# A change to a kernel

A Trainium2 kernel in raw Bass. Each change is traced through the code before it is run; then its result is given, and at the end why.

## The inputs

From the reference program:

~~~python
D_MODEL = 1024
BATCH = 1
SEQ = 1024
DEPTH = 1
RET_HEADS = 4
RET_DK = 128
RET_DV = 256
RET_CHUNK = 128
RET_QK = RET_HEADS * RET_DK
RET_V = RET_HEADS * RET_DV
ROPE_BASE = 10000.0
CONV_WIDTH = 1024
CONV_K = 3
IN_SPLITS = (RET_QK, RET_QK, RET_V, RET_V, CONV_WIDTH, CONV_WIDTH, CONV_WIDTH, D_MODEL, D_MODEL)
IN_WIDTH = 2 * RET_QK + 2 * RET_V + 3 * CONV_WIDTH + 2 * D_MODEL
PEER_HEADS = 8
PEER_NKEYS = 128
PEER_NEXPERTS = PEER_NKEYS * PEER_NKEYS
PEER_QDIM = 256
PEER_HALF = PEER_QDIM // 2
PEER_TOPK = 16
PEER_TOK_BLOCK = 128
PLE_DIM = 256
EPS = 1e-6
kernel_name = "hybrid_retention_shortconv_peer_block"
_drawn_inputs = setup_inputs
def setup_inputs(seed: int = 0) -> dict:
    key = jax.random.key(seed)
    ks = jax.random.split(key, 24)
    f32 = jnp.float32
    nrm = lambda k, shape, scale: jax.random.normal(k, shape, f32) * scale
    return {
        "x": nrm(ks[0], (BATCH, SEQ, D_MODEL), 1.0),
        "p": nrm(ks[1], (DEPTH, BATCH, SEQ, PLE_DIM), 1.0),
        "g_mix": 1.0 + nrm(ks[2], (DEPTH, D_MODEL), 0.01),
        "w_in": nrm(ks[3], (DEPTH, D_MODEL, IN_WIDTH), D_MODEL ** -0.5),
        "conv_w": nrm(ks[4], (DEPTH, CONV_K, CONV_WIDTH), CONV_K ** -0.5),
        "conv_b": nrm(ks[5], (DEPTH, CONV_WIDTH), 0.01),
        "w_ret_up": nrm(ks[6], (DEPTH, RET_V, D_MODEL), RET_V ** -0.5),
        "w_conv_up": nrm(ks[7], (DEPTH, CONV_WIDTH, D_MODEL), CONV_WIDTH ** -0.5),
        "w_out": nrm(ks[8], (DEPTH, D_MODEL, D_MODEL), D_MODEL ** -0.5),
        "g_ffn": 1.0 + nrm(ks[9], (DEPTH, D_MODEL), 0.01),
        "w_peer_q": nrm(ks[10], (DEPTH, D_MODEL, PEER_HEADS * PEER_QDIM), D_MODEL ** -0.5),
        "peer_k1": nrm(ks[11], (DEPTH, PEER_HEADS, PEER_NKEYS, PEER_HALF), PEER_HALF ** -0.5),
        "peer_k2": nrm(ks[12], (DEPTH, PEER_HEADS, PEER_NKEYS, PEER_HALF), PEER_HALF ** -0.5),
        "peer_u": nrm(ks[13], (DEPTH, PEER_NEXPERTS, D_MODEL), D_MODEL ** -0.5),
        "peer_v": nrm(ks[14], (DEPTH, PEER_NEXPERTS, D_MODEL), 0.5),
        "g_ple": 1.0 + nrm(ks[15], (DEPTH, D_MODEL), 0.01),
        "w_ple_proj": nrm(ks[16], (DEPTH, PLE_DIM, D_MODEL), PLE_DIM ** -0.5),
        "w_ple_gate": nrm(ks[17], (DEPTH, D_MODEL, D_MODEL), D_MODEL ** -0.5),
        "g_final": 1.0 + nrm(ks[18], (D_MODEL,), 0.01),
    }
def setup_inputs(seed=0):
    import zlib
    import numpy as np
    out = dict(_drawn_inputs(seed))
    spreads = {}
    factors = {'conv_b': 3.753, 'g_ffn': 2.716, 'g_ple': 8.0, 'g_final': 5.812}
    for name, (base, spread) in spreads.items():
        noise = np.random.default_rng([zlib.crc32(name.encode()), seed]).standard_normal(out[name].shape)
        drawn = base * np.exp(spread * noise) if base else spread * noise
        out[name] = __import__('jax').numpy.asarray(drawn.astype(out[name].dtype))
    for name, factor in factors.items():
        out[name] = (out[name] * factor).astype(out[name].dtype)
    return out
~~~

## The kernel

This version passes the check below. Parts that the changes do not touch are left out, as marked.

~~~python
import collections
from contextlib import ExitStack
import numpy as np
import concourse.bass as bass
from concourse import mybir
F32 = mybir.dt.float32
F32R = mybir.dt.float32r
BF16 = mybir.dt.bfloat16
U32 = mybir.dt.uint32
ALU = mybir.AluOpType
ACT = mybir.ActivationFunctionType
AX_X = mybir.AxisListType.X
P = 128
D = 1024
T = 1024
DC = D // P
HALF = 512
HEADS, DK, DV = 4, 128, 256
CHUNK = 128
# ... lines 20 to 23 left out
EPS = 1e-6
ROOT = 0.5 ** (2 / 3)
ROOT_V = 2.0 ** (2 / 3)
# ... lines 27 to 44 left out
NS = 3
TS = NS * P
TDN = T - TS
# ... lines 48 to 62 left out
WIDTH = (TS, TDN)
START = (0, TS)
CHUNKS = (TS // CHUNK, TDN // CHUNK)
# ... lines 66 to 70 left out
STAT_TURN = 2
# ... lines 72 to 112 left out
def row_homes():
    homes, before, turn, last, used = [], [], [], {}, collections.Counter()
# ... lines 115 to 121 left out
        last[home] = k
# ... lines 123 to 130 left out
class Scratch:
    def __init__(self, uses, filled, before):
        self.uses, self.filled0, self.before = uses, filled, before
    def at(self, name):
        return [n for n, _ in self.uses].index(name)
    def slot(self, name):
# ... lines 137 to 142 left out
    def drained(self, name):
        return self.free(name) + 1
# ... lines 145 to 157 left out
class Steps:
# ... lines 159 to 163 left out
    def then(self, ins):
        self.mark(ins)
        self.eng.wait_ge(self.sem, self.n)
# ... lines 167 to 174 left out
def build(nc, x_t, p_t, stream, u_rows, v_rows, key_t, gains, conv_c, rope, head_c, shape_c, out_t,
          score_d, act_d, gate_d, res_d):
    with ExitStack() as ctx:
# ... lines 178 to 200 left out
        ones_d = lay("ones_d", [P, P], F32)
        ones_v = lay("ones_v", [P, P], F32)
        gain = lay("gain", [P, 4, DC], F32)
        convc = lay("convc", [P, DC, 4], F32)
        eps_t = lay("eps_t", [P, 1], F32)
        eps_v = lay("eps_v", [P, 1], F32)
# ... lines 207 to 215 left out
        for ps in range(2):
# ... lines 217 to 223 left out
        res = lay("res", [P, DC, T], F32)
        hot = nc.alloc_sbuf_tensor_at("hot", [P, DC, T], F32, offset=res0)
        nt0, rowb, sg, pbuf, z = [], [], [], [], []
# ... lines 227 to 235 left out
        sqb = [r[:, 0:2, :] for r in rowb]
        nt1 = [r[:, 2, :] for r in rowb]
        nt2 = [r[:, 3, :] for r in rowb]
# ... lines 239 to 243 left out
        for ps in range(2):
# ... lines 245 to 334 left out
        main = [psum("main0"), psum("main1")]
        scr = [psum("scr0"), psum("scr1")]
        acc, h_ps = scr[0], scr[1]
        def cols(t, ps):
            return t[:, 0:TS] if ps == 0 else t[:, :].rearrange("p (a n) -> p a n", a=2)[:, :, 0:HD]
        def alike(ap, ps):
            return ap if ps == 0 else ap.rearrange("p (a n) -> p a n", a=2)
        def res_row(c, ps):
            if ps == 2:
                return res[:, c, :]
            at = slice(START[ps], START[ps] + WIDTH[ps])
            return res[:, c, at] if isinstance(c, int) else res[:, bass.ds(c, 1), at].rearrange("p a t -> p (a t)")
# ... lines 347 to 349 left out
                return hot[:, 4 * at:4 * at + 4, 0:2 * P].rearrange("p t (a n) -> p a t n", a=2)
            home = hot[:, :, 2 * P:3 * P] if at == 2 else oh[:, :, :]
            return home.rearrange("p (a t) n -> p a t n", a=2)
        def hot_key(i, which, t):
# ... lines 354 to 359 stand in the diff
        hi_made = sem("hi_made")
        tile_split = sem("tile_split")
        tile_done = sem("tile_done")
        main_drained = [sem("main_drained0"), sem("main_drained1")]
        scr_filled = sem("scr_filled")
        scr_drained = [sem("scr_drained0"), sem("scr_drained1")]
        consts_in = sem("consts_in")
        rope_in = [sem("rope_in0"), sem("rope_in1")]
        stat_filled = sem("stat_filled")
        stat_drained = sem("stat_drained")
        x_in = [[sem(f"x_in{ps}_{c}") for c in range(DC)] for ps in range(2)]
        ones_set = sem("ones_set")
        sq_done = sem("sq_done")
        sq_added = sem("sq_added")
        std_done = sem("std_done")
        row_made = sem("row_made")
# ... lines 376 to 387 left out
        gstd_done = sem("gstd_done")
# ... lines 389 to 435 left out
        out_ready = sem("out_ready")
# ... lines 437 to 441 left out
        def _(sp):
# ... lines 443 to 445 left out
            def load_x(ps):
                for c in range(DC):
                    sp.dma_start(res[:, c, START[ps]:START[ps] + WIDTH[ps]],
                                 x_t[c * P:(c + 1) * P, START[ps]:START[ps] + WIDTH[ps]]).then_inc(x_in[ps][c], 16)
# ... lines 450 to 506 left out
        def _(pool):
# ... lines 508 to 563 left out
            for tile in range(2 * S1, 2 * B_PAIR):
# ... lines 565 to 573 left out
                if 0 <= first < PRE:
                    pool.wait_ge(v_hi_made, first + 1)
                    pool.tensor_tensor(v_tile(v_lo, first), v_raw[:, first, :], v_tile(v_hi, first).bitcast(F32),
                                       ALU.subtract).then_inc(v_split, 1)
# ... lines 578 to 582 left out
            for n in range(NE):
                if n == PRE:
                    pool.wait_ge(dot_done, A_DOTS)
                if n >= PRE:
                    pool.wait_ge(v_hi_made, n + 1)
                    pool.tensor_tensor(v_tile(v_lo, n), raw[:, n % 2, :], v_tile(v_hi, n).bitcast(F32),
                                       ALU.subtract).then_inc(v_split, 1)
# ... lines 590 to 615 left out
        def _(pe):
            def tile_mm(tile, use, s, rhs_hi, rhs_lo, ready=None, norm=None, amid=None, parts=FULL):
                pe.wait_ge(tile_split, tile + 1)
                pe.wait_ge(main_drained[s], use + 1)
                for c in range(DC):
                    if ready is not None:
                        pe.wait_ge(row_lo, ready + c + 1)
                    if norm is not None:
                        pe.wait_ge(norm_lo[c % 2], 4 * norm + c // 2 + 1)
                    if amid is not None and c == DC // 2:
                        amid()
                    for wt, rows in ((w_hi, rhs_hi), (w_hi, rhs_lo), (w_lo, rhs_hi)):
                        for dst, src, n in parts:
                            last = pe.matmul(main[s][:, dst:dst + n],
                                             wt[:, s, c * P:(c + 1) * P],
                                             rows[:, c, src:src + n],
                                             start=(c == 0 and wt is w_hi and rows is rhs_hi),
                                             stop=(c == DC - 1 and wt is w_lo))
                last.then_inc(tile_done, 1)
# ... lines 635 to 650 stand in the diff
            pe.sem_inc(gates_filled, 2)
            pe.sem_inc(b_filled, 8)
            pe.sem_inc(b_drained, 2)
            def out_part(m, h, ps, e):
                slot = fill(m, f"o{e}")
                for n in range(CHUNKS[ps]):
                    dst = slot[:, n * CHUNK:(n + 1) * CHUNK]
                    crossed = n > 0 or ps == 1
                    last = pe.matmul(dst, vtok[ps][:, n, e * P:(e + 1) * P], sdec[ps][:, n, :],
                                     start=True, stop=not crossed)
                    if crossed:
                        before = state[ps][:, n - 1, e * P:(e + 1) * P] if n else carry[:, h - 1, e * P:(e + 1) * P]
                        last = pe.matmul(dst, before, qT[ps][:, n * CHUNK:(n + 1) * CHUNK], start=False, stop=True)
                last.then_inc(scr_filled, 1)
            def to_tokens(m, ps, name, src):
                slot = fill(m, name)
                for n in range(CHUNKS[ps]):
                    last = pe.transpose(slot[:, n * P:(n + 1) * P], src[:, n * P:(n + 1) * P], ident[:, :])
                last.then_inc(scr_filled, 1)
            def head(h, ps, first=False):
                m = retention_scratch(h, ps)
                tile, use, heads = 2 * S1 * ps + 6 * h, S1 * ps + 3 * h, HEADS * ps + h
                at, hi, lo = PARTS[ps], a_hi[ps], a_lo[ps]
                tile_mm(tile, use, 0, hi, lo, norm=2 * ps if first else None, parts=at)
                if not first:
                    pe.wait_ge(states_ready, heads)
                    pe.wait_ge(scr_drained[0], m.free("o0"))
# ... lines 678 to 682 left out
                if not first:
                    pe.wait_ge(ysum_ready, heads)
                    column_mean(m, "mean", ones_v, nt2[ps], WIDTH[ps])
                pe.wait_ge(kq_ready, 2 * heads + 1)
                to_tokens(m, ps, "kT", kT[ps])
                pe.wait_ge(kq_ready, 2 * heads + 2)
                slot = fill(m, "scores")
# ... lines 690 to 694 left out
                if not first:
                    pe.wait_ge(ysqsum_ready, heads)
# ... lines 697 to 703 left out
                pe.wait_ge(scr_drained[1], m.drained("v1"))
                slot = fill(m, "kv")
# ... lines 706 to 709 left out
            def key_scores(h, s, ps):
                m = query_scratch(h, ps)
                pe.wait_ge(main_drained[s], S1 * ps + Q_PAIR + h + 2)
                slot = fill(m, f"s{s}")
# ... lines 714 to 724 left out
            def mixers(ps):
# ... lines 726 to 757 left out
                with pe.Fori(1, DC) as n:
                    of_a(base + M2_PAIR + n, 0)
                    of_mix(base + M2_PAIR + n, 1)
                with pe.Fori(0, DC // 2) as i:
# ... lines 762 to 772 stand in the diff
            for c in range(DC):
                pe.wait_ge(row_made, DC + c + 1)
                for t, slot in enumerate((scr[0], scr[1], main[0])):
                    last = pe.transpose(slot[:, c * P:(c + 1) * P], rowb[0][:, c % 4, t * P:(t + 1) * P], ident[:, :])
# ... lines 777 to 782 left out
            norm_mean(2, 1, 0)
            with pe.Fori(STAT_TURN + 1, PH) as h:
                queries(h, 0)
            key_scores(PH - 1, 1, 0)
# ... lines 787 to 793 stand in the diff
            with pe.Fori(1, PH) as h:
                queries(h, 1)
            key_scores(PH - 1, 1, 1)
            def quarter(m, half, first=None):
                for w in range(2):
# ... lines 799 to 802 left out
                    for k in range(4):
                        last = pe.matmul(scr[1][:, w * HALF + k * P:w * HALF + (k + 1) * P],
                                         hot_key(half + w, 1, k), hot_key(half + w, 0, k), start=True, stop=True)
                    last.then_inc(gates_filled, 1)
            def select(j):
                pe.wait_ge(picked_ready, j + 1)
                pe.wait_ge(gates_drained, 32 * j + 2)
                for k in range(3):
                    last = pe.transpose(scr[1][:, k * P:(k + 1) * P], picked[:, k, :], ident[:, :])
# ... lines 812 to 814 left out
            pe.wait_ge(scr_drained[1], query_scratch(PH - 1, 1).drained("s1"))
# ... lines 816 to 838 left out
            def group(b, u, turns, last_turn=None):
                for dt in range(DC):
# ... lines 841 to 844 left out
                    slot = main[(dt + turns) % 2]
# ... lines 846 to 898 left out
            def out_mean(half):
                pe.wait_ge(sq_added, DC * (6 + half))
                at = half * HALF
                pe.matmul(scr[half][:, 0:HALF], ones_d[:, :], nt2[2][:, at:at + HALF], start=True, stop=True) \
                    .then_inc(stat_filled, 1)
            ple_part(0)
            norm_mean(4, 2, 0)
            for n in range(1, DC):
                ple_part(n)
            for t in range(2 * DC):
                half, n = divmod(t, DC)
                tile_mm(F_TILE + t, F_MAIN + t // 2, t % 2, b_hi, b_lo, norm=4 + half if n == 0 else None,
                        parts=((0, half * HALF, HALF),))
# ... lines 912 to 915 left out
        def _(act):
            def square(norm, c, ps, src):
                i = DC * norm + c
                if i > 1:
                    act.wait_ge(sq_added, i - 1)
                act.activation(sqb[ps][:, c % 2, :], src, ACT.Square).then_inc(sq_done, 1)
            def rough_rstd(ps, slot, done, eps, scale):
                act.activation(nt0[ps][:, :], slot[:, 0:(TS, TDN, T)[ps]], ACT.Abs_reciprocal_sqrt, bias=eps[:, 0:1],
                               scale=scale).then_inc(done, 1)
            def norm_std(norm, ps, slot):
                act.wait_ge(stat_filled, norm + 1)
                rough_rstd(ps, scr[slot], std_done, eps_t, -1.0 / ROOT)
            def hi_rows(dst, norm, ps):
                for c in range(DC):
                    act.wait_ge(row_made, norm * DC + c + 1)
                    act.copy(dst[:, c, :], rowb[ps][:, c % 4, :]).then_inc(row_hi, 1)
            def high_half(tile, pair, s):
                act.wait_ge(raw_in[s], 16 * pair + 16)
# ... lines 934 to 937 left out
            act.sem_inc(act_st[0], 16)
            act.sem_inc(act_st[1], 16)
            act.sem_inc(gate_st[0], 16)
            act.sem_inc(gate_st[1], 16)
            act.sem_inc(score_st[0], 16)
            act.sem_inc(score_st[1], 16)
# ... lines 944 to 957 left out
            def head(h, ps, first=False, last=False):
                m = retention_scratch(h, ps)
                tile, heads, w = 2 * S1 * ps + 6 * h, HEADS * ps + h, WIDTH[ps]
                if not first:
                    for e in range(2):
                        act.wait_ge(scr_filled, m.filled(f"o{e}"))
                        act.wait_ge(ret_ready, 2 * heads - 1)
                        act.copy(y[ps][:, e, :], scr[e][:, 0:w]).then_inc(scr_drained[e], 1)
                if last:
                    ret_hi(range(0, 3), ps)
                if not last:
                    if not first:
                        act.wait_ge(states_ready, heads)
                        load_head(head_c[bass.ds(h, 1)].rearrange("a p n -> p (a n)"))
                    act.wait_ge(tile_done, tile + 3)
                    act.copy(alike(vrow[ps][:, :], ps), cols(main[0], ps)).then_inc(main_drained[0], 1)
                if not first:
                    for e in range(2):
                        act.wait_ge(centered, 2 * heads - 1 + e)
                        act.activation(sqb[ps][:, e, :], y[ps][:, e, :], ACT.Square).then_inc(ysq_ready, 1)
                if last:
                    ret_hi(range(3, 4), ps)
                if not last:
                    act.wait_ge(scr_filled, m.filled("kT"))
                    act.wait_ge(headc_in, 32 * heads + 32)
                    act.activation(ktok[ps][:, :, :].rearrange("p n k -> p (n k)"), scr[1][:, 0:w], ACT.Copy,
                                   scale=headz[:, 0:1]).then_inc(scr_drained[1], 1)
                if not first:
                    act.wait_ge(scr_filled, m.filled("var"))
                    rough_rstd(ps, scr[1], gstd_done, eps_v, -(D // DV) / ROOT_V)
                if not last:
                    act.wait_ge(scr_filled, m.filled("v0"))
                    act.copy(vtok[ps][:, :, 0:P], scr[0][:, 0:w].rearrange("p (n k) -> p n k", n=CHUNKS[ps])) \
                        .then_inc(scr_drained[0], 1)
                    act.wait_ge(tile_done, tile + 4)
                    act.copy(alike(vrow[ps][:, :], ps), cols(main[1], ps)).then_inc(main_drained[1], 1)
                    act.wait_ge(scr_filled, m.filled("v1"))
                    act.copy(vtok[ps][:, :, P:DV], scr[1][:, 0:w].rearrange("p (n k) -> p n k", n=CHUNKS[ps])) \
                        .then_inc(scr_drained[1], 1)
                    act.wait_ge(tile_done, tile + 5)
                    if not first:
                        act.wait_ge(ret_ready, 2 * heads + 1)
                    act.activation(alike(g[ps][:, 0, :], ps), cols(main[0], ps), ACT.Sigmoid).then_inc(sig_ready, 1)
                    act.wait_ge(tile_done, tile + 6)
                    act.activation(alike(g[ps][:, 1, :], ps), cols(main[1], ps), ACT.Sigmoid).then_inc(sig_ready, 1)
            def mixers(ps, after_heads):
# ... lines 1004 to 1019 left out
                done = 3 * DC * ps
# ... lines 1021 to 1034 left out
                with act.Fori(0, DC // 2) as i:
                    for k in range(2):
                        pair = base + C_PAIR + 3 * i + (3 * k) // 2
                        act.wait_ge(tile_done, 2 * pair + k + 1)
                        act.wait_ge(merged_done, done + DC + 2 * i + k + 1)
                        act.copy(alike(sg[ps][:, :], ps), cols(main[k], ps)).then_inc(main_drained[k], 1)
# ... lines 1041 to 1050 left out
                for c in range(DC):
                    act.wait_ge(merged_done, done + 2 * DC + c + 2)
# ... lines 1053 to 1057 left out
                norm = 1 + 2 * ps
                with act.Fori(0, DC // 2) as i:
                    for s in range(2):
# ... lines 1061 to 1063 left out
                        act.wait_ge(sq_added, DC * norm + 2 * i + s - 1)
                        act.activation(sqb[ps][:, s, :], res_row(2 * i + s, ps), ACT.Square).then_inc(sq_done, 1)
# ... lines 1066 to 1068 left out
            def query(h, s, ps):
                act.wait_ge(tile_done, 2 * (S1 * ps + Q_PAIR + h) + s + 1)
                act.copy(alike(qrow[ps][:, s, :], ps), cols(main[s], ps)).then_inc(main_drained[s], 1)
# ... lines 1072 to 1075 left out
            for cs in (slice(0, 2), slice(2, DC)):
                act.dma_start(kept[:, cs, :], res[:, cs, 0:TS]).then_inc(res_st[cs.start // 2], 16)
# ... lines 1078 to 1097 left out
            for h in range(1, PH):
# ... lines 1099 to 1102 left out
                turn = 4 * (h - STAT_TURN - 2)
# ... lines 1104 to 1214 left out
            for e in range(NE):
# ... lines 1216 to 1227 left out
                if 0 <= j < ND:
                    if k in QUARTERS:
                        gates_out(16 * j + QUARTERS.index(k))
                    if k + 1 in QUARTERS:
                        q = QUARTERS.index(k + 1)
                        weigh_hots(16 * j + q)
                        if 16 * j + q == swap_at:
                            act.wait_ge(dot_done, 2 * P)
                            act.copy(scr[0][:, :], atok[2][:, :]).then_inc(atok_in, 1)
# ... lines 1237 to 1264 left out
            act.dma_start(res[:, :, 0:TS], kept).then_inc(res_in, 16)
# ... lines 1266 to 1292 left out
            def ple_out(n):
# ... lines 1294 to 1297 left out
                    act.wait_ge(ple_filled, n - n // 4 + 1)
                act.copy(ple[:, n, :], main[s][:, :]).then_inc(main_drained[s], 1)
            act.wait_ge(b_drained, turn_item(2) + 3)
            for c in range(DC):
                act.wait_ge(b_drained, item(DC * (NGRP - 1) + c) + 3)
                square(4, c, 2, res[:, c, :])
            def row_std(half):
                n0 = nt0[2][:, half * HALF:(half + 1) * HALF]
                act.activation(n0, scr[0][:, half * HALF:(half + 1) * HALF], ACT.Abs_reciprocal_sqrt,
                               bias=eps_t[:, 0:1], scale=-1.0 / ROOT).then_inc(std_done, 1)
            def row_of_b(k):
                half, c = divmod(k, DC)
                at = slice(half * HALF, (half + 1) * HALF)
                act.wait_ge(row_made, 4 * DC + k + 1)
                act.copy(b_hi[:, c, at], rowb[2][:, c % 4, at]).then_inc(row_hi, 1)
            ple_out(0)
            act.wait_ge(stat_filled, 5)
            row_std(0)
            row_std(1)
            for n in range(1, 4):
                ple_out(n)
            for k in range(DC):
                row_of_b(k)
                if k % 2:
                    ple_out(4 + k // 2)
            def out_std(half):
                at = slice(half * HALF, (half + 1) * HALF)
                n0 = nt0[2][:, at]
                act.wait_ge(stat_filled, 6 + half)
                act.activation(n0, scr[half][:, 0:HALF], ACT.Abs_reciprocal_sqrt, bias=eps_t[:, 0:1],
                               scale=-1.0 / ROOT).then_inc(std_done, 1)
            for t in range(2 * DC):
                half, n = divmod(t, DC)
                at, s = slice(half * HALF, (half + 1) * HALF), t % 2
                act.wait_ge(tile_done, F_TILE + t + 1)
                act.wait_ge(f_added, t + 1)
                act.activation(fg[:, s, 0:HALF], main[s][:, 0:HALF], ACT.Sigmoid).then_inc(main_drained[s], 1)
                act.wait_ge(f_added, t + 3)
                act.wait_ge(sq_added, 5 * DC + t - 1)
                act.activation(sqb[2][:, s, 0:HALF], res[:, n, at], ACT.Square).then_inc(sq_done, 1)
# ... lines 1338 to 1344 left out
        def _(dve):
            steps = Steps(dve, dve_step)
            def add_square(norm, c, ps):
                i = DC * norm + c
                dve.wait_ge(sq_done, i + 1)
                if c == 0:
                    dve.tensor_copy(nt2[ps][:, :], sqb[ps][:, 0, :]).then_inc(sq_added, 1)
# ... lines 1352 to 1367 stand in the diff
                        dve.wait_ge(norm_lo[c % 2], 4 * norm + c // 2 - 1)
# ... lines 1369 to 1375 stand in the diff
                    if c + 2 < DC:
                        row(c + 2)
                    dve.wait_ge(row_hi, first + c + 1)
                    dve.tensor_tensor(dst_lo[:, c, :], rowb[ps][:, c % 4, :], dst_hi[:, c, :].bitcast(F32),
                                      ALU.subtract).then_inc(norm_lo[0], 1)
# ... lines 1381 to 1383 left out
                dve.wait_ge(norm_lo[0], 4 * norm + 4)
                dve.wait_ge(norm_lo[1], 4 * norm + 4)
            dve.memset(ones_d[:, :], -1.0 / D).then_inc(ones_set, 1)
            dve.memset(ones_v[:, :], 1.0 / DV).then_inc(ones_set, 1)
            dve.memset(eps_v[:, :], EPS / ROOT_V)
            dve.memset(eps_t[:, :], EPS / ROOT).then_inc(ones_set, 1)
            dve.sem_inc(ret_ready, 1)
# ... lines 1391 to 1397 stand in the diff
            norm_rows(0, 0, 0, 0, a_lo[0], a_hi[0])
            def settled():
                dve.wait_ge(dve_step, steps.n)
            def rank(src, v, rest, pairs, pairs_left, index, value):
                settled()
                for s in range(2):
                    steps.mark(dve.max(v[:, s, 0:8], src[s]))
                yield
                settled()
                for s in range(2):
                    steps.mark(dve.max_index(index(s, 0), v[:, s, 0:8], src[s]))
                    steps.mark(dve.match_replace(rest[:, s, :], v[:, s, 0:8], src[s], LOWEST))
# ... lines 1410 to 1450 left out
            def pick_begin(values, sums):
# ... lines 1452 to 1455 left out
                dve.sem_inc(tops_ready, 1)
# ... lines 1457 to 1466 left out
            def pick_key(ix, at, same, dst, which, between=lambda: None):
                heads = ix.shape[1]
# ... lines 1469 to 1503 left out
            def dot(left_to_do=1):
                for _ in range(left_to_do):
# ... lines 1506 to 1529 left out
                    else:
                        dve.wait_ge(dot_done, k)
                        dve.scalar_tensor_tensor(acc[:, :], got[:, :], s_dot[:, t, n:n + 1], acc[:, :],
                                                 ALU.mult, ALU.add).then_inc(dot_done, 1)
            def dot_until(k):
                dot(max(0, k - at_dot[0]))
            def weigh_sparse(t):
                dve.wait_ge(s_gelu, t + 1)
                steps.then(dve.tensor_tensor(s_dot[:, t, :], s_dot[:, t, :], s_gate[:, t, :], ALU.mult))
                dve.sem_inc(s_ready, 1)
            def rotary(ps, dst, s):
# ... lines 1541 to 1543 left out
                dve.tensor_copy(w[64:128], cols(main[s], ps)[0:64]).then_inc(main_drained[s], 1)
            def rotary_end(ps, dst):
                steps.then(dve.tensor_tensor(swapped[ps][:, :], swapped[ps][:, :], sin[ps][:, :], ALU.mult))
                dve.tensor_tensor(dst[:, :], dst[:, :], swapped[ps][:, :], ALU.add).then_inc(kq_ready, 1)
# ... lines 1548 to 1552 left out
            def head(h, ps, first=False, last=False):
                m = retention_scratch(h, ps)
                heads, n_ch, w = HEADS * ps + h, CHUNKS[ps], WIDTH[ps]
                tile, use = 2 * S1 * ps + 6 * h, S1 * ps + 3 * h
                if not last:
                    for s, dst in ((0, kT[ps]), (1, qT[ps])):
# ... lines 1559 to 1561 left out
                        if not (first and s == 0):
                            dve.wait_ge(kq_ready, 2 * heads + s)
# ... lines 1564 to 1569 left out
                if not first:
                    for e in range(2):
                        dve.wait_ge(scr_drained[e], m.drained(f"o{e}"))
                    dve.tensor_tensor(nt2[ps][:, :], y[ps][:, 0, :], y[ps][:, 1, :], ALU.add).then_inc(ysum_ready, 1)
                    dve.wait_ge(scr_filled, m.filled("mean"))
# ... lines 1575 to 1577 left out
                    dve.wait_ge(centered, 2 * heads)
                    dve.sem_inc(scr_drained[0], 1)
                if last:
                    lo_of(ps, DC, mix_lo[ps], mix_hi[ps], range(0, 1))
                if not last:
                    dve.wait_ge(scr_filled, m.filled("scores"))
                    dve.wait_ge(headc_in, 32 * heads + 32)
                    dve.tensor_tensor(sdec[ps][:, :, :], scr[0][:, 0:w].rearrange("p (n i) -> p n i", n=n_ch),
                                      headc[:, 0:CHUNK].unsqueeze(1).to_broadcast([P, n_ch, CHUNK]),
                                      ALU.mult).then_inc(scr_drained[0], 1)
                    q3 = qT[ps][:, :].rearrange("p (n i) -> p n i", n=n_ch)
                    dve.wait_ge(kq_ready, 2 * heads + 2)
                    dve.tensor_tensor(q3, q3, xi.unsqueeze(1).to_broadcast([P, n_ch, CHUNK]), ALU.mult) \
                        .then_inc(qxi_ready, 1)
                    if ps:
                        rank_some(10 if first else 5)
                if not first:
                    dve.wait_ge(ysq_ready, 2 * heads)
                    dve.tensor_tensor(nt2[ps][:, :], sqb[ps][:, 0, :], sqb[ps][:, 1, :], ALU.add) \
# ... lines 1597 to 1603 stand in the diff
                    for e in range(2):
                        dve.tensor_tensor(res_row(2 * (h - 1) + e, ps), y[ps][:, e, :], g[ps][:, e, :], ALU.mult) \
                            .then_inc(ret_ready, 1)
                if not last:
                    for e in range(2):
                        if ps:
                            rank_some((15, 8)[e] if first else (10, 10)[e] if h < HEADS - 1 else (10, 0)[e])
                        dve.wait_ge(sig_ready, 2 * heads + e + 1)
                        dve.tensor_tensor(alike(g[ps][:, e, :], ps), alike(g[ps][:, e, :], ps), cols(main[e], ps),
                                          ALU.mult).then_inc(main_drained[e], 1)
                    dve.wait_ge(scr_filled, m.filled("kv"))
                    for n in range(3 + ps):
                        kv = scr[0][:, n * DV:(n + 1) * DV]
                        held = row_of(carry, h)
                        dst = held if ps == 0 and n == 2 else state[ps][:, n, :]
                        if n == 0 and ps == 0:
                            ins = dve.tensor_copy(dst, kv)
                        else:
                            ins = dve.scalar_tensor_tensor(dst, state[ps][:, n - 1, :] if n else held, headz[:, 1:2],
                                                           kv, ALU.mult, ALU.add)
                        if n == 2 + ps:
                            ins.then_inc(scr_drained[0], 1)
                            dve.wait_ge(scr_drained[0], m.drained("kv"))
                            dve.sem_inc(states_ready, 1)
# ... lines 1628 to 1631 left out
            def mixers(ps, spare):
# ... lines 1633 to 1646 left out
                def gated(n):
# ... lines 1648 to 1651 left out
                    dve.tensor_tensor(alike(res_row(n, ps), ps), cols(main[1], ps), alike(sg[ps][:, :], ps),
                                      ALU.mult).then_inc(main_drained[1], 1)
                    dve.wait_ge(main_drained[1], pair + 2)
                    dve.sem_inc(merged_done, 1)
                    spare(2 * (M1_PAIR + n) + 1)
                def conv(i):
                    for k in range(2):
# ... lines 1659 to 1671 left out
                        dve.tensor_tensor(alike(pb[:, 2:WIDTH[ps] + 2], ps), cols(main[s_ch], ps),
                                          alike(sg[ps][:, :], ps), ALU.mult).then_inc(main_drained[s_ch], 1)
                        dve.wait_ge(main_drained[s_ch], pair_ch + 2)
                        dve.sem_inc(merged_done, 1)
# ... lines 1676 to 1689 left out
                        dve.sem_inc(z_ready, 1)
                        dve.wait_ge(z_hi, DC * ps + j + 1)
                        dve.tensor_tensor(row_of(mix_lo[ps], j), zs[:, :], row_of(mix_hi[ps], j).bitcast(F32),
                                          ALU.subtract).then_inc(z_used, 1)
                        spare(2 * C_PAIR + 6 * i + 3 * k + 2)
                def merge(n):
# ... lines 1696 to 1701 left out
                    dve.tensor_tensor(alike(sg[ps][:, :], ps), cols(main[1], ps), alike(sg[ps][:, :], ps), ALU.mult) \
                        .then_inc(main_drained[1], 1)
                    dve.wait_ge(main_drained[1], pair + 2)
                    steps.then(dve.tensor_tensor(r, r, sg[ps][:, :], ALU.add))
                    dve.sem_inc(merged_done, 1)
                    if not isinstance(n, int) or n < DC - 1:
                        spare(2 * (M2_PAIR + n) + 1)
                def add_out(i):
                    norm = 1 + 2 * ps
                    for s in range(2):
                        r = res_row(2 * i + s, ps)
                        at = DC * norm + 2 * i + s
                        dve.wait_ge(x_in[ps][2 * i + s], 32)
# ... lines 1715 to 1723 stand in the diff
                    with dve.Fori(0, DC) as n:
                        gated(n)
                    dve.memset(pbuf[0][:, 0:2], 0.0).then_inc(ones_set, 1)
                    dve.wait_ge(ones_set, 4)
# ... lines 1728 to 1756 left out
                norm = 1 + 2 * ps
# ... lines 1758 to 1768 left out
            def rank_first(h):
                m = query_scratch(h, 1)
                dve.wait_ge(scr_drained[1], m.drained("s1"))
                for part, _ in enumerate(rank((stage[:, 0, 0:P], stage[:, 1, 0:P]), v16, left, cand, candl,
                                              lambda a, at: sel_ix[:, h, a * TOPK + at:a * TOPK + at + 8],
                                              lambda at: sel_v[:, h, at:at + 8])):
                    if part == 2:
                        settled()
                        dve.sem_inc(head_ranked, 1)
# ... lines 1778 to 1792 left out
            def unpack(j):
# ... lines 1794 to 1798 left out
                dve.sem_inc(sel_drained, 1)
# ... lines 1800 to 1862 left out
            def weigh(b, k):
# ... lines 1864 to 1868 left out
                dve.tensor_tensor(h3, h3, gate_in[half][:, :, k % HG, :], ALU.mult).then_inc(h32_ready, 1)
# ... lines 1870 to 1874 left out
            def drain(step):
                r = res[:, step % DC, TS:T].rearrange("p (a t) -> p a t", a=2)
                dve.wait_ge(b_filled, 8 + item(step) + 1)
                dve.tensor_tensor(r, main[item(step) % 2][:, :].rearrange("p (a t) -> p a t", a=2)[:, :, 0:HD], r,
                                  ALU.add).then_inc(b_drained, 1)
# ... lines 1880 to 1903 left out
            def p_low(c):
                dve.wait_ge(row_hi, 8 * DC + c + 1)
                dve.tensor_tensor(p_lo[:, c, :], p_raw[:, c, :], p_hi[:, c, :].bitcast(F32), ALU.subtract) \
# ... lines 1907 to 1915 left out
                    for c in range(6 - 3 * to_come, 9 - 3 * to_come):
                        add_square(4, c, 2)
            for c in range(6, DC):
# ... lines 1919 to 1936 stand in the diff
                dve.tensor_tensor(b_lo[:, c, at], rowb[2][:, c % 4, at], b_hi[:, c, at].bitcast(F32),
                                  ALU.subtract).then_inc(norm_lo[0], 1)
            half_rstd(4, 0, scr[0][:, 0:HALF])
# ... lines 1940 to 1947 left out
            half_rstd(4, 1, scr[0][:, HALF:2 * HALF])
            for q in norm_lo:
                dve.wait_ge(q, 4 * 5)
# ... lines 1951 to 1958 stand in the diff
                dve.wait_ge(main_drained[s], F_MAIN + t // 2 + 2)
                steps.then(dve.tensor_tensor(fg[:, s, 0:HALF], fg[:, s, 0:HALF], ple[:, n, at], ALU.mult))
                dve.tensor_tensor(res[:, n, at], res[:, n, at], fg[:, s, 0:HALF], ALU.add).then_inc(f_added, 1)
                dve.wait_ge(sq_done, 5 * DC + t + 1)
                dve.wait_ge(sq_added, 5 * DC + t)
                dve.tensor_tensor(nt2[2][:, at], nt2[2][:, at], sqb[2][:, s, 0:HALF], ALU.add).then_inc(sq_added, 1)
# ... lines 1965 to 1971 left out
                if t == DC - 2:
                    for q in norm_lo:
                        dve.wait_ge(q, 4 * 6)
                    steps.then(dve.memset(nt2[2][:, HALF:2 * HALF], 0.0))
                if t == DC + 3:
                    half_rstd(6, 0, scr[0][:, 0:HALF])
# ... lines 1978 to 1986 left out
def shape_constants():
    f = np.float32
    half = DK // 2
# ... lines 1990 to 1993 left out
    scale = f(DK) ** f(-0.5)
# ... lines 1995 to 2006 left out
def kernel(x, p, g_mix, w_in, conv_w, conv_b, w_ret_up, w_conv_up, w_out, g_ffn, w_peer_q, peer_k1,
# ... lines 2008 to 2013 left out
    at = np.cumsum([0, 4, 4, 8, 8, 8, 8, 8, 8, 8])
# ... lines 2015 to 2047 left out
    ins = [nc.dram_tensor(k, v.shape, F32, kind="ExternalInput").ap() for k, v in arrays.items()]
# ... lines 2049 to 2056 left out
~~~

## The check

Each version is built for the chip and then run in the instruction-level simulator with its race detector on. The run must end, and the outputs must be finite and agree with the reference within bounds. A version can fail by a data race, a semaphore race, a deadlock, NaN or inf, wrong values, a read of memory that it has not written, or a refusal by the build. The simulator fills memory that was never written with NaN and refuses most reads of bytes that still belong to an earlier tile.

## Change 1, to the kernel above

~~~diff
--- before.py
+++ after.py
@@ -354,6 +354,10 @@
             return hot_half(i)[:, which:which + 1, t:t + 1, :].rearrange("p a t n -> p (a t n)")
         def v_tile(halves, n):
             return halves[n % 4 // 2][:, n % 2, :]
+        def rstd_of(norm, ps):
+            if norm == 2:
+                return nt0[ps][:, :]
+            return main[1][:, 0:WIDTH[ps]]
         def row_of(t, c):
             return t[:, c, :] if isinstance(c, int) else t[:, bass.ds(c, 1), :].rearrange("p a t -> p (a t)")
         raw_in = [sem("raw_in0"), sem("raw_in1")]
@@ -635,16 +639,21 @@
             def fill(m, name):
                 pe.wait_ge(scr_drained[m.slot(name)], m.free(name))
                 return scr[m.slot(name)]
-            def mean_into(slot, ones, src, w):
+            def mean_into(slot, ones, src, w, start=True, stop=True):
                 for at in range(0, w, HALF):
                     n = min(HALF, w - at)
-                    last = pe.matmul(slot[:, at:at + n], ones[:, :], src[:, at:at + n], start=True, stop=True)
+                    last = pe.matmul(slot[:, at:at + n], ones[:, :], src[:, at:at + n], start=start, stop=stop)
                 return last
             def column_mean(m, name, ones, src, w):
                 mean_into(fill(m, name), ones, src, w).then_inc(scr_filled, 1)
             def norm_mean(norm, ps, slot):
                 pe.wait_ge(sq_added, DC * (norm + 1))
                 mean_into(scr[slot], ones_d, nt2[ps], (TS, TDN, T)[ps]).then_inc(stat_filled, 1)
+            def norm_mean_of_two(norm, ps, slot):
+                pe.wait_ge(sq_added, DC * (norm + 1) - 1)
+                mean_into(scr[slot], ones_d, nt2[ps], WIDTH[ps], stop=False)
+                pe.wait_ge(sq_done, DC * (norm + 1))
+                mean_into(scr[slot], ones_d, sqb[ps][:, 1, :], WIDTH[ps], start=False).then_inc(stat_filled, 1)
             for q in (main_drained[0], main_drained[1], scr_drained[0], scr_drained[1]):
                 pe.sem_inc(q, 1)
             pe.sem_inc(gates_drained, 2)
@@ -762,11 +771,11 @@
                     for s in range(2):
                         of_a(base + O_PAIR + i, s, ready=2 * DC * ps + DC if s == 0 else None)
             pe.wait_ge(ones_set, 3)
-            norm_mean(0, 0, 0)
+            norm_mean_of_two(0, 0, 0)
             pe.wait_ge(consts_in, 16 * 4)
             mixers(0)
             pe.wait_ge(scr_drained[1], SCRATCH_R[1] + 1)
-            norm_mean(1, 0, 1)
+            norm_mean_of_two(1, 0, 1)
             pe.wait_ge(scr_drained[0], SCRATCH_R[0] + 1)
             pe.wait_ge(stat_drained, 2)
             pe.wait_ge(main_drained[0], Q_PAIR + 1)
@@ -787,7 +796,7 @@
             pe.wait_ge(stat_drained, 3)
             mixers(1)
             pe.wait_ge(dot_done, P)
-            norm_mean(3, 1, 1)
+            norm_mean_of_two(3, 1, 1)
             pe.wait_ge(stat_drained, 4)
             pe.wait_ge(keys_in, 32)
             queries(0, 1, True)
@@ -1352,16 +1361,20 @@
                 else:
                     dve.wait_ge(sq_added, i)
                     dve.tensor_tensor(nt2[ps][:, :], nt2[ps][:, :], sqb[ps][:, c % 2, :], ALU.add).then_inc(sq_added, 1)
-            def newton(ps, slot, rough, rough_done, drained, value, eps, middle):
-                n0, n2 = nt0[ps][:, :], nt2[ps][:, :]
+            def newton(ps, slot, rough, rough_done, drained, value, eps, middle, inner, root):
+                n0 = nt0[ps][:, :]
                 dve.wait_ge(rough, rough_done)
-                steps.then(dve.tensor_tensor(n2, n0, n0, ALU.mult))
-                dve.scalar_tensor_tensor(n2, slot[:, 0:(TS, TDN, T)[ps]], eps, n2, ALU.subtract, ALU.mult) \
+                dve.scalar_tensor_tensor(inner, slot[:, 0:(TS, TDN, T)[ps]], eps, n0, ALU.subtract, ALU.mult) \
                     .then_inc(drained, 1)
                 dve.wait_ge(drained, value)
-                steps.then(dve.scalar_tensor_tensor(n0, n2, middle, n0, ALU.add, ALU.mult))
+                steps.then(dve.tensor_tensor(inner, inner, n0, ALU.mult))
+                steps.then(dve.scalar_tensor_tensor(root, inner, middle, n0, ALU.add, ALU.mult))
             def norm_rstd(norm, ps, slot):
-                newton(ps, scr[slot], std_done, norm + 1, stat_drained, norm + 1, EPS, 3 * ROOT)
+                if norm != 2:
+                    dve.wait_ge(stat_filled, norm + 1)
+                    dve.sem_inc(sq_added, 1)
+                newton(ps, scr[slot], std_done, norm + 1, stat_drained, norm + 1, EPS, 3 * ROOT,
+                       nt2[ps][:, :] if norm == 2 else rstd_of(norm, ps), rstd_of(norm, ps))
             def norm_rows(norm, ps, first, which, dst_lo, dst_hi, spare=lambda: None):
                 def row(c):
                     if c >= 4:
@@ -1369,7 +1382,7 @@
                         if norm == 1:
                             dve.wait_ge(row_turned, c - 3)
                     dve.scalar_tensor_tensor(rowb[ps][:, c % 4, :], res_row(c, ps), gain[:, which, c:c + 1],
-                                             nt0[ps][:, :], ALU.mult, ALU.mult).then_inc(row_made, 1)
+                                             rstd_of(norm, ps), ALU.mult, ALU.mult).then_inc(row_made, 1)
                 row(0)
                 row(1)
                 for c in range(0, DC, 2):
@@ -1391,7 +1404,7 @@
             dve.sem_inc(merged_done, 1)
             dve.sem_inc(z_used, 1)
             dve.sem_inc(f_added, 2)
-            for c in range(DC):
+            for c in range(DC - 1):
                 add_square(0, c, 0)
             norm_rstd(0, 0, 0)
             dve.wait_ge(consts_in, 16 * 4)
@@ -1597,7 +1610,8 @@
                         .then_inc(ysqsum_ready, 1)
                     if last:
                         lo_of(ps, DC, mix_lo[ps], mix_hi[ps], range(1, 4))
-                    newton(ps, scr[1], gstd_done, heads, scr_drained[1], m.drained("var"), EPS * DV / D, 0.75 * ROOT_V)
+                    newton(ps, scr[1], gstd_done, heads, scr_drained[1], m.drained("var"), EPS * DV / D, 0.75 * ROOT_V,
+                           nt2[ps][:, :], nt0[ps][:, :])
                     for e in range(2):
                         steps.mark(dve.tensor_tensor(y[ps][:, e, :], y[ps][:, e, :], nt0[ps][:, :], ALU.mult))
                     settled()
@@ -1715,9 +1729,11 @@
                         dve.wait_ge(tile_done, 2 * (base + O_PAIR + i) + s + 1)
                         dve.tensor_tensor(alike(r, ps), cols(main[s], ps), alike(r, ps), ALU.add) \
                             .then_inc(main_drained[s], 1)
-                        dve.wait_ge(sq_done, at + 1)
-                        dve.wait_ge(sq_added, at)
-                        dve.tensor_tensor(nt2[ps][:, :], nt2[ps][:, :], sqb[ps][:, s, :], ALU.add).then_inc(sq_added, 1)
+                        if 2 * i + s < DC - 1:
+                            dve.wait_ge(sq_done, at + 1)
+                            dve.wait_ge(sq_added, at)
+                            dve.tensor_tensor(nt2[ps][:, :], nt2[ps][:, :], sqb[ps][:, s, :], ALU.add) \
+                                .then_inc(sq_added, 1)
                         if not isinstance(i, int) or 2 * i + s < DC - 1:
                             spare(2 * (O_PAIR + i) + s)
                 if ps == 0:
@@ -1919,18 +1935,18 @@
                 add_square(4, c, 2)
             def half_rstd(turn, half, mean):
                 at = slice(half * HALF, (half + 1) * HALF)
-                n0, n2 = nt0[2][:, at], nt2[2][:, at]
+                n0, root = nt0[2][:, at], scr[1][:, at] if turn == 4 else scr[half][:, HALF:2 * HALF]
                 dve.wait_ge(std_done, turn + half + 1)
-                steps.then(dve.tensor_tensor(n2, n0, n0, ALU.mult))
-                dve.scalar_tensor_tensor(n2, mean, EPS, n2, ALU.subtract, ALU.mult).then_inc(stat_drained, 1)
+                dve.scalar_tensor_tensor(root, mean, EPS, n0, ALU.subtract, ALU.mult).then_inc(stat_drained, 1)
                 dve.wait_ge(stat_drained, turn + half + 1)
-                steps.then(dve.scalar_tensor_tensor(n0, n2, 3 * ROOT, n0, ALU.add, ALU.mult))
+                steps.then(dve.tensor_tensor(root, root, n0, ALU.mult))
+                steps.then(dve.scalar_tensor_tensor(root, root, 3 * ROOT, n0, ALU.add, ALU.mult))
             def half_row(half, c):
                 at = slice(half * HALF, (half + 1) * HALF)
                 if c >= 4:
                     dve.wait_ge(norm_lo[c % 2], 4 * (4 + half) + c // 2 - 1)
                 dve.scalar_tensor_tensor(rowb[2][:, c % 4, at], res[:, c, at], gain[:, 2, c:c + 1],
-                                         nt0[2][:, at], ALU.mult, ALU.mult).then_inc(row_made, 1)
+                                         scr[1][:, at], ALU.mult, ALU.mult).then_inc(row_made, 1)
             def half_low(half, c):
                 at = slice(half * HALF, (half + 1) * HALF)
                 dve.wait_ge(row_hi, 8 * DC + 2 + DC * half + c + 1)
@@ -1951,8 +1967,8 @@
             steps.then(dve.memset(nt2[2][:, 0:HALF], 0.0))
             def out_row(half, c):
                 at = slice(half * HALF, (half + 1) * HALF)
-                dve.scalar_tensor_tensor(res[:, c, at], res[:, c, at], gain[:, 3, c:c + 1], nt0[2][:, at],
-                                         ALU.mult, ALU.mult).then_inc(out_ready, 1)
+                dve.scalar_tensor_tensor(res[:, c, at], res[:, c, at], gain[:, 3, c:c + 1],
+                                         scr[half][:, HALF:2 * HALF], ALU.mult, ALU.mult).then_inc(out_ready, 1)
             for t in range(2 * DC):
                 half, n = divmod(t, DC)
                 at, s = slice(half * HALF, (half + 1) * HALF), t % 2
~~~

### Trace

1. The diff, in order.
 - `rstd_of` is new: `nt0[ps]` for norm 2, else `main[1][:, 0:WIDTH[ps]]` (PSUM).
 - `mean_into` gains `start`/`stop`. `norm_mean_of_two` is new: it waits on `sq_added` and `sq_done` and reads `nt2` and `sqb[ps][:, 1, :]`. Norms 0, 1 and 3 call it.
 - `newton` gains `inner` and `root` and drops the n0² product. `norm_rstd` adds a `stat_filled` wait and a `sq_added` increment. `row` reads `rstd_of`.
 - Norm 0 loses its eighth `add_square`, and `add_out` loses the add for c = 7.
 - The head's `newton` call passes `nt2`, `nt0`.
 - `half_rstd`, `half_row` and `out_row` keep the result in `scr[1]` or in `scr[half][:, HALF:]`.

2. Counts of `sq_added`. Norm 0 makes seven adds (c = 0..6), so the value is 7. The tensor engine waits for 8·1 − 1 = 7, multiplies `nt2`, then waits for `sq_done` 8. ScalarE's square c = 7 has i = 7 and waits for `sq_added` 6, so it runs. The mean raises `stat_filled` to 1. VectorE waits for 1, and `dve.sem_inc(sq_added, 1)` makes 8.
 - Norm 1: c = 0 waits for 8. ScalarE's last square waits for 8+6+1−1 = 14, which six adds give. The seventh add makes 15, the value awaited, and the increment makes 16. Norm 2 keeps the whole `norm_mean` and waits for 24. Norm 3 runs 24..31, then 32; norm 4 starts at 32. Every total matches the old numbering at each norm's end, and there is no cycle.

3. Can the bare `sem_inc` overtake the seventh add, being a sequencer instruction? It stands behind `dve.wait_ge(stat_filled, norm + 1)`. That mean was issued only after `sq_added` reached the seventh add's value. The add has therefore completed, and the increments are ordered.

4. Is `if 2 * i + s < DC - 1` decided by Python, or is `i` a loop register? A few lines above, the same function has `dve.wait_ge(x_in[ps][2 * i + s], 32)`, and `x_in[ps]` is a Python list. A list needs an integer index, so `i` is an integer and only i = 3, s = 1 skips the add.

5. Does the two-part mean accumulate? For ps = 0, w = 384: one matmul with start true and stop false, then one with start false. For ps = 1, w = 640: columns 0..511 and 512..639 lie in two banks, each started once and then added to. No other matmul stands between. The Trainium skill's PSUM page says a `first_mm` clears bits only in the bank holding its output, so the second bank's start leaves the first alone. Column 7 goes to `sqb` row 7 % 2 = 1, the row read.

6. Aliasing: `sqb` is `rowb[:, 0:2]` and `nt2` is `rowb[:, 3]`. Can `row(1)` overwrite `sqb[:, 1]` while the tensor engine reads it? `row` comes after `norm_rstd`, which waits for `stat_filled`, raised by the last matmul reading that row. The read of `nt2` is earlier on the same in-order engine, so `row(3)` is safe too. The next ScalarE use of `sqb` in norm 0 lies behind `norm_std`, which waits for the same semaphore.

7. Operands of the new `newton`. First: `inner` ← (`slot` − eps)·`n0`, with `slot` in PSUM and `n0` in SBUF. Then `inner`·`n0`, then (`inner` + middle)·`n0`. `row` takes `res_row` and `main[1]`. Each has one PSUM tensor input, within the limit the PSUM page gives, and writes to PSUM are in the matmul accumulators' 4-byte type. The value is (m − eps)·n0², as before. The first result is awaited through `drained`, the others through `steps.then`. The head call uses `nt2` and writes `nt0` in place elementwise, as the old form did.

8. Is `main[1]` free while it holds the rstd? The first tile on slot 1 needs only `main_drained[1]` ≥ 1, which the seeding already gives, so that wait does not protect it.
 - Norm 0: the first head's slot 0 tile has `norm=0`. It waits `norm_lo[c % 2]` ≥ c//2 + 1 for c = 0..7, that is, all eight low rows, each made after its `row`. Slot 1 tiles follow on the same queue, and matmuls run in program order.
 - Norm 1: the transposes wait for `row_made` up to 16 and write only `scr[0]`, `scr[1]` and `main[0]`. Nothing goes to `main[1]` before c = 7 was awaited.
 - Norm 3: `queries(0, 1, True)` comes next; its body is left out. Its first tile reads all eight rows of norm 3, so it needs the same wait. Norm 2, whose work overlaps queries, stays on `nt0`.

9. Is the earlier content of `main[1]` gone when `inner` is written? The last output tile on slot 1 is awaited through `tile_done` and read by VectorE's add into `res`. The square of that same row needs the sum, and its `sq_done` leads through the mean and `stat_filled` back to VectorE. The dropped add loses no order: its `sq_done` wait now sits on the tensor engine.

10. The tail. `n0, root = nt0..., scr[1][:, at] if turn == 4 else ...` parses as two values. At turn 4 the mean is in `scr[0]` and the root in `scr[1]`. The last readers of `scr[1]` fed the expert groups, whose outputs VectorE drained after `b_filled`. `ple_part`'s results are copied from `main`, not `scr[1]`.
 - At turn 6 half 0 the mean is in `scr[0]` columns 0..511 and the root in 512..1023, another bank. The old mean there was read by ScalarE before `std_done` and by VectorE before `stat_drained` 6.
 - `out_mean(1)` writes `scr[1]` columns 0..511, where half 0's rstd of norm 4 was. The slot tiles with `norm=4` and `norm=5`, ahead of it on the queue, waited for all those rows. `out_row(1)` then reads columns 512..1023, a different bank from the mean's.

11. Weighing. The riskiest new access is the rstd kept in `main[1]`, since the seeded `main_drained[1]` does not guard it. The slot 0 tile's wait on all eight `norm_lo` values, and `row_made` for norm 1, close it. The body of `queries` and some waits in the norm 1 and norm 3 code remain unprinted. The printed lines show no fault, so the forecast is that the version passes.

Verdict before the run: it passes the check (chance of passing: 85 in 100).

### Result

The version passed the check. It also gave the right result on a Trainium2 chip.

## Why change 1 passed

A near version was refused by the build:

~~~text
AssertionError: tensor_tensor: in0 and in1 cannot both be in PSUM; an instruction reads at most one non-scalar input from PSUM (copy one to SBUF first)
  line 1353, in build: @block.vector
  line 1408, in _: norm_rstd(0, 0, 0)
  line 1376, in norm_rstd: newton(ps, scr[slot], std_done, norm + 1, stat_drained, norm + 1, EPS, 3 * ROOT, rstd_of(norm, ps))
  line 1367, in newton: steps.then(dve.tensor_tensor(n2, n0, n0, ALU.mult))
~~~

From that version to this one (the hunks that bear on the fault; 4 others are left out):

~~~diff
--- before.py
+++ after.py
@@ -929,10 +929,10 @@
                     act.wait_ge(sq_added, i - 1)
                 act.activation(sqb[ps][:, c % 2, :], src, ACT.Square).then_inc(sq_done, 1)
-            def rough_rstd(ps, slot, done, eps, scale, dst):
-                act.activation(dst, slot[:, 0:(TS, TDN, T)[ps]], ACT.Abs_reciprocal_sqrt, bias=eps[:, 0:1],
+            def rough_rstd(ps, slot, done, eps, scale):
+                act.activation(nt0[ps][:, :], slot[:, 0:(TS, TDN, T)[ps]], ACT.Abs_reciprocal_sqrt, bias=eps[:, 0:1],
                                scale=scale).then_inc(done, 1)
             def norm_std(norm, ps, slot):
                 act.wait_ge(stat_filled, norm + 1)
-                rough_rstd(ps, scr[slot], std_done, eps_t, -1.0 / ROOT, rstd_of(norm, ps))
+                rough_rstd(ps, scr[slot], std_done, eps_t, -1.0 / ROOT)
             def hi_rows(dst, norm, ps):
                 for c in range(DC):
@@ -1362,17 +1362,18 @@
                     dve.wait_ge(sq_added, i)
                     dve.tensor_tensor(nt2[ps][:, :], nt2[ps][:, :], sqb[ps][:, c % 2, :], ALU.add).then_inc(sq_added, 1)
-            def newton(ps, slot, rough, rough_done, drained, value, eps, middle, n0):
-                n2 = nt2[ps][:, :]
+            def newton(ps, slot, rough, rough_done, drained, value, eps, middle, inner, root):
+                n0 = nt0[ps][:, :]
                 dve.wait_ge(rough, rough_done)
-                steps.then(dve.tensor_tensor(n2, n0, n0, ALU.mult))
-                dve.scalar_tensor_tensor(n2, slot[:, 0:(TS, TDN, T)[ps]], eps, n2, ALU.subtract, ALU.mult) \
+                dve.scalar_tensor_tensor(inner, slot[:, 0:(TS, TDN, T)[ps]], eps, n0, ALU.subtract, ALU.mult) \
                     .then_inc(drained, 1)
                 dve.wait_ge(drained, value)
-                steps.then(dve.scalar_tensor_tensor(n0, n2, middle, n0, ALU.add, ALU.mult))
+                steps.then(dve.tensor_tensor(inner, inner, n0, ALU.mult))
+                steps.then(dve.scalar_tensor_tensor(root, inner, middle, n0, ALU.add, ALU.mult))
             def norm_rstd(norm, ps, slot):
                 if norm != 2:
                     dve.wait_ge(stat_filled, norm + 1)
                     dve.sem_inc(sq_added, 1)
-                newton(ps, scr[slot], std_done, norm + 1, stat_drained, norm + 1, EPS, 3 * ROOT, rstd_of(norm, ps))
+                newton(ps, scr[slot], std_done, norm + 1, stat_drained, norm + 1, EPS, 3 * ROOT,
+                       nt2[ps][:, :] if norm == 2 else rstd_of(norm, ps), rstd_of(norm, ps))
             def norm_rows(norm, ps, first, which, dst_lo, dst_hi, spare=lambda: None):
                 def row(c):
@@ -1935,10 +1936,10 @@
             def half_rstd(turn, half, mean):
                 at = slice(half * HALF, (half + 1) * HALF)
-                n0, n2 = scr[1][:, at] if turn == 4 else scr[half][:, HALF:2 * HALF], nt2[2][:, at]
+                n0, root = nt0[2][:, at], scr[1][:, at] if turn == 4 else scr[half][:, HALF:2 * HALF]
                 dve.wait_ge(std_done, turn + half + 1)
-                steps.then(dve.tensor_tensor(n2, n0, n0, ALU.mult))
-                dve.scalar_tensor_tensor(n2, mean, EPS, n2, ALU.subtract, ALU.mult).then_inc(stat_drained, 1)
+                dve.scalar_tensor_tensor(root, mean, EPS, n0, ALU.subtract, ALU.mult).then_inc(stat_drained, 1)
                 dve.wait_ge(stat_drained, turn + half + 1)
-                steps.then(dve.scalar_tensor_tensor(n0, n2, 3 * ROOT, n0, ALU.add, ALU.mult))
+                steps.then(dve.tensor_tensor(root, root, n0, ALU.mult))
+                steps.then(dve.scalar_tensor_tensor(root, root, 3 * ROOT, n0, ALU.add, ALU.mult))
             def half_row(half, c):
                 at = slice(half * HALF, (half + 1) * HALF)
~~~

The rule comes from the message and from the Trainium skill's PSUM page: a VectorE instruction may take at most one tensor input from PSUM. The page says a second one reads as zeros with no error on the chip, whereas the build refuses it here.

The break point is the Newton step, now that the result lives in `main[1]`. In the near version `norm_std` wrote the rough root to `rstd_of(norm, ps)`, which is `main[1]` for norm 0. `newton` got that as `n0`, so `dve.tensor_tensor(n2, n0, n0, ALU.mult)` read PSUM twice: the refused call, reached through `norm_rstd(0, 0, 0)`.

In this version `n0 = nt0[ps][:, :]` is in SBUF. The square is gone: `slot` − eps is multiplied by `n0`, `inner` by `n0`, and `inner` + middle by `n0`, so no instruction takes more than one tensor from PSUM (for norm 2 and the head, `inner` is `nt2` in SBUF and only the first instruction reads PSUM). `half_rstd` had the same square on `scr`, and the same rewrite removes it; the near build stopped before reaching it (not run).

Keeping the value in `main[1]` is safe because in norm 0 the first slot 0 tile awaits all eight low rows through `norm_lo` before any slot 1 tile, and in norm 1 the transposes await `row_made` up to 16; for norm 3 the printed lines do not show the wait.

The trace in hindsight. The forecast was right. Step 7 decided it: it listed each new instruction's operands and found one PSUM input in each, which is exactly where the near version broke. Steps 2, 5, 8 and 10 closed the counts and the reuse of PSUM: `sq_added` reaches 7, 15 and 31 before the means and 8, 16 and 32 after the added increments; `row_made` reaches 16 in norm 1. Step 8 on norm 3 rested on the unprinted body of `queries`, and step 10 on unprinted lines around the expert groups and the calls of `out_mean`. The run found no race at those places, and the chip result was right.

To carry over. When a VectorE intermediate moves from SBUF to PSUM, recheck every instruction that reads it, squares included, for a second PSUM tensor input, and find the wait that keeps the next matmul off that bank.
